# Two-layer context/latent backbone with mixed attention and gathered product-key experts

A Trainium2 kernel in raw Bass, and a series of changes to it. Each change is traced through the code, then its result is given.

`make_plan` builds one list of stages, in which background work (norms, projections, attention, expert picks) is woven with a stream of `quads`, each covering four expert slots. For every slot DVE forms a dot product in `dot`, ACT turns it into a weight in `weigh`, and the expert's value row is added by PE into `VSUM` for the first three slots of a quad and by DVE into `ACC` for the fourth. `EXPERT` is a ring of 8 slots: Pool reuses a slot only after `used_pe` or `used_dve` shows its last use, and `dot` waits for `landed[j]`. PSUM banks are handed over in numbered order, with `filled_a`/`emptied_a` and `filled_b`/`emptied_b` counting fills and evacuations on both sides. `DOT`, `GEL`, `WEI` and `DIAG` are ordered by `dots_ready`, `gelu_ready`, `wei_ready` and `diag_ready`, which count slots, `diag_ready` only those of PE.

## The inputs

The reference program's inputs, by name, type and shape:

~~~text
x: float32 [1, 256, 1024]
c: float32 [1, 1024]
ctx: float32 [1, 256, 1024]
c_ctx: float32 [1024]
norm_attn_g: float32 [2, 1024]
norm_ffn_g: float32 [2, 1024]
w_ada: float32 [2, 1024, 6144]
b_ada: float32 [2, 6144]
w_in: float32 [2, 1024, 2208]
mla_q_norm_g: float32 [2, 384]
mla_wq_up: float32 [2, 384, 512]
mla_wq_rope: float32 [2, 384, 256]
mla_kv_norm_g: float32 [2, 256]
mla_wk_up: float32 [2, 256, 512]
mla_wv_up: float32 [2, 256, 512]
diff_lambda: float32 [2, 4, 64]
diff_subnorm_g: float32 [2, 128]
w_out: float32 [2, 1024, 1024]
peer_wq: float32 [2, 1024, 2048]
peer_subkeys: float32 [2, 2, 128, 128]
peer_u: float32 [2, 16384, 1024]
peer_v: float32 [2, 16384, 1024]
final_norm_g: float32 [1024]
~~~

## The kernel

This version passes the check below. Parts that the changes do not touch are left out, as marked.

~~~python
import math
from contextlib import ExitStack
import concourse.bass as bass
from concourse import mybir
F32 = mybir.dt.float32
U32 = mybir.dt.uint32
ALU = mybir.AluOpType
ACT = mybir.ActivationFunctionType
AX_X = mybir.AxisListType.X
P = 128
D = 1024
KD = D // P
DEPTH = 2
TILES = 4
EPS = 1e-6
QR, KVR, RD = 384, 256, 32
MH, MD = 8, 64
MQ = MD + RD
DH, DD = 4, 64
PH, TOPK, NK = 8, 16, 128
SLOTS = PH * TOPK
W = 512
NA = 3
NB = 3
WSLOTS = 4
KP = 2
RING = 8
HB = 3
UNIT = 8
QUADS = SLOTS // 4
BY_PE = 3
AHEAD = 3
BOTH = (0, 1)
CTX, LAT = 0, 1
CHUNKS = {"cq": (0, 384), "kv": (384, 288), "qd": (672, 512), "kd": (1184, 512), "vd": (1696, 512)}
HALVES = ((0, KD // 2), (KD // 2, KD))
SC_M = MQ ** -0.5
SC_D = DD ** -0.5
LOWEST = -3.0e38
R_C, R_CC, R_NA, R_NF, R_QN, R_KN, R_SN = 0, 8, 16, 32, 48, 54, 58
ROWS = 60
MODS = 6 * KD
def lam_init(l):
    return 0.8 - 0.6 * math.exp(-0.3 * l)
def blocks_of(l, g):
    return [4 * l + 2 * g - (2 if l else 0) + t for t in range(2)]
def block_home(b):
    return (0, b) if b < 4 else (1, b - 2)
def front(l, g, ts=BOTH):
    full = not (l == DEPTH - 1 and g == CTX)
    out = [("stat", l, g, t, 1) for t in ts] + [("norm", l, g, t, 1) for t in ts]
# ... lines 52 to 67 left out
def attention(l, g, t):
    return [("attn", l, g, t, i) for i in range(-1, MH + DH + 1)] + [("hnorm", l, g, t), ("heads", l, g, t)]
def outward(l, g, ts):
    out = []
    for n in range(2):
        out += [("gates", l, g, n, ts)] + [("out", l, g, n, ts, half) for half in range(2)]
    out += [("stat", l, g, t, 2) for t in ts]
    for t in ts:
        out += [("norm", l, g, t, 2), ("back", l, g, t)]
    return out
def pick(l, g, ts):
    return [("pick", l, g, h, ts) for h in range(PH + 1)]
def modulation(l, n0, n1):
    out = []
    for n in range(n0, n1):
        out.append(("ada", l, n))
        if n > n0:
            out.append(("adat", l, n - 1))
    return out + [("adat", l, n1 - 1)]
# ... lines 87 to 93 left out
            continue
        to = done * len(second) // total
        out += second[at:to]
        at = max(at, to)
    return out + second[at:]
COST = {"stat": (30, 0), "norm": (40, 0), "in": (0, 35), "turn": (0, 10), "root": (5, 5), "up": (0, 25), "attn": (35, 0),
        "hnorm": (20, 0), "heads": (20, 0), "gates": (10, 0), "out": (0, 35), "back": (20, 0), "pick": (0, 85),
        "ada": (50, 0), "adat": (5, 0), "mod": (5, 0)}
PER_TILE = {"in": 4, "turn": 4, "root": 4, "up": 4, "out": 4, "pick": 4}
def cost(s):
    each, per_tile = COST[s[0]]
    return each + per_tile * (len(s[PER_TILE[s[0]]]) if s[0] in PER_TILE else 0)
def weave(placed, background, stream):
    out, at, done = [], 0, 0
    total = sum(cost(s) for s in background)
    seen = set(placed)
    def step():
        nonlocal at
        out.append(stream[at])
        seen.add(stream[at])
        at += 1
    def picked(s):
        if s[0] != "quads":
            return True
        l, tile = block_home(s[1])
        return any(("pick", l, tile // 2, s[2] // 4 + 1, ts) in seen for ts in (BOTH, (tile % 2,)))
    for n, s in enumerate(background):
        for c in needed(s):
            while c not in seen:
                step()
        out.append(s)
        done += cost(s)
        to = done * len(stream) // total
        while at < to and picked(stream[at]) and not (stream[at][0] == "close" and s[0] in ("in", "out") and s[-1] == 0):
            step()
        seen.add(s)
    out.append(("picked", len(placed)))
    while at < len(stream):
        assert picked(stream[at])
        step()
    return out
def needed(s):
    if s[0] == "stat" and s[1] > 0 and s[4] == 1:
        return [("close", 2 * s[2] + s[3])]
    if s[0] == "back":
        b = blocks_of(s[1], s[2])[s[3]]
        return [("close", b - HB)] if b >= HB else []
    return []
def spans(plan):
    out = []
    for s in plan:
        if s[0] == "quads" and out and out[-1][0] == "quads" and out[-1][1] == s[1] and out[-1][3] == s[2]:
            out[-1] = ("quads", s[1], out[-1][2], s[3])
        else:
            out.append(s)
    return out
def stream_of(b, first=0, last=QUADS):
    return [("quads", b, q, q + 1) for q in range(first, last)] + ([("close", b)] if last == QUADS else [])
def make_plan():
    plan = [("consts",)]
    plan += modulation(0, 0, 4) + [("mod", 0, 1)] + front(0, CTX, BOTH)
    plan += mingle(attention(0, CTX, 0), modulation(0, 4, 10)) + [("mod", 0, 2)] + outward(0, CTX, (0,))
    first = pick(0, CTX, (0,))
    plan += first[:2]
    rest = (mingle(attention(0, CTX, 1), modulation(0, 10, 12)) + outward(0, CTX, (1,)) + pick(0, CTX, (1,)) + front(0, LAT, BOTH)
            + attention(0, LAT, 0) + attention(0, LAT, 1) + outward(0, LAT, BOTH))
    picks = pick(0, LAT, BOTH)
    plan += weave(plan, first[2:] + rest + picks[:3], stream_of(0) + stream_of(1, 0, QUADS - AHEAD))
    picks = mingle(picks[3:], modulation(1, 0, 4)) + [("mod", 1, 1)]
    fronts = mingle(front(1, CTX, BOTH) + front(1, LAT, (0,)), modulation(1, 4, 12)) + [("mod", 1, 2)]
    plan += weave(plan, picks, stream_of(1, QUADS - AHEAD) + stream_of(2, 0, QUADS - 2 * AHEAD))
    plan += weave(plan, fronts, stream_of(2, QUADS - 2 * AHEAD) + stream_of(3))
    plan += front(1, LAT, (1,)) + attention(1, LAT, 0) + outward(1, LAT, (0,))
    first, picks = pick(1, LAT, (0,)), pick(1, LAT, (1,))
    plan += first[:2]
    rest = first[2:] + attention(1, LAT, 1) + outward(1, LAT, (1,)) + picks[:3]
    plan += weave(plan, rest, stream_of(4, 0, QUADS - AHEAD))
    plan += weave(plan, picks[3:], stream_of(4, QUADS - AHEAD) + [("last", 0)] + stream_of(5, 0, QUADS - 2 * AHEAD))
    plan += stream_of(5, QUADS - 2 * AHEAD) + [("last", 1)]
    at = {s: n for n, s in enumerate(plan)}
    for s in plan:
        for c in needed(s):
            assert at[c] < at[s], "a block is closed too late"
    return spans(plan)
PLAN = make_plan()
def late(plan):
    out = []
    for s in plan:
        if s[0] == "quads" and out and out[-1][0] not in ("quads", "close", "last"):
            out.insert(len(out) - 1, s)
        else:
            out.append(s)
    at = {s: n for n, s in enumerate(out)}
    for s in out:
        if s[0] == "quads":
            l, tile = block_home(s[1])
            ready = [at["pick", l, tile // 2, (s[3] - 1) // 4 + 1, ts] for ts in (BOTH, (tile % 2,))
                     if ("pick", l, tile // 2, (s[3] - 1) // 4 + 1, ts) in at]
            assert ready[0] < at[s], "quads before their pick"
    return out
FINAL_GAIN_AFTER = sum(s[0] == "norm" for s in PLAN[:PLAN.index(("norm", DEPTH - 1, CTX, 1, 1)) + 1])
def parts_of(q0, q1):
    out, q = [], q0
    while q < q1:
        m = (q1 - q) // 4 * 4
# ... lines 199 to 207 left out
def tmp_slot(name):
    return {"qd": 0, "kd": 2, "cq": 0, "kv": 2}[name]
def root_at(name, t):
    return (0 if name == "cq" else 2) + t
def slot_no(b, q, i=0):
    return b * SLOTS + q * 4 + i
class Ring:
    def __init__(self, banks):
        self.banks, self.n = banks, 0
    def next(self):
        self.n += 1
        return self.banks[(self.n - 1) % len(self.banks)], self.n
class Ticks:
    def __init__(self):
        self.n = {}
    def __call__(self, name):
        self.n[name] = self.n.get(name, 0) + 1
        return self.n[name]
    def so_far(self, name):
        return self.n.get(name, 0)
def backbone(nc, a, out):
    ctx = ExitStack()
    with ctx:
        def sb(name, shape, dt=F32):
            return ctx.enter_context(nc.sbuf_tensor(name, shape, dt))
        def sem(name):
            return ctx.enter_context(nc.semaphore(name))
        X = sb("X", [P, TILES, D])
        H2 = sb("H2", [P, HB, D])
        HT = sb("HT", [P, KD, 2 * P])
        KTM = sb("KTM", [MQ, MH, TILES * P])
        VM = sb("VM", [P, TILES, MH * MD])
        KTD = sb("KTD", [P, DH, TILES * P])
        VD = sb("VD", [P, TILES, DH * 2 * DD])
        QTM = sb("QTM", [MQ, MH, 2 * P])
        QTD = sb("QTD", [P, DH, 2 * P])
        EXPERT = sb("EXPERT", [P, RING, 2 * D])
        WT = sb("WT", [P, WSLOTS, KP, W])
        SCR = sb("SCR", [P, 4096])
        ACC = sb("ACC", [P, D])
        IDX = sb("IDX", [P, HB, SLOTS], U32)
        GATE = sb("GATE", [P, HB, SLOTS])
        FIX = sb("FIX", [P, 2, UNIT], U32)
        IDN = sb("IDN", [P, P])
        ONES = sb("ONES", [P, P])
        GD = sb("GD", [P, 4, P])
        DIAG = sb("DIAG", [P, BY_PE, P])
        COL = sb("COL", [P, 2, 2 * MODS])
        ST = sb("ST", [P, 2, KD])
        MROW = sb("MROW", [2, 2, W])
        MOD = sb("MOD", [P, DEPTH, MODS, 2])
        SKT = sb("SKT", [P, DEPTH * 2, P])
        LS = sb("LS", [P, 2 * DEPTH])
        LE = sb("LE", [P, 2 * DEPTH])
        LAM = sb("LAM", [P, DEPTH])
        SUBG = sb("SUBG", [P, DEPTH])
        ROPM = sb("ROPM", [P, 2, 2, RD])
        ROPD = sb("ROPD", [P, 2, 2, DD])
        IOTA = sb("IOTA", [P, TOPK])
        EPST = sb("EPST", [P, 1])
        KR = sb("KR", [P, 2, RD])
        SS = sb("SS", [P, 4])
        SQ = sb("SQ", [P, 4])
        RS = sb("RS", [P, 4])
        NS = sb("NS", [P, 1])
        NQ = sb("NQ", [P, 1])
        NR = sb("NR", [P, 1])
        MX = sb("MX", [P, 2, 2])
        NM = sb("NM", [P, 2, 2])
        SUM = sb("SUM", [P, 2, 2])
        INV = sb("INV", [P, 2, 2])
        SV = sb("SV", [P, 2, TOPK])
        SI = sb("SI", [P, 2, TOPK], U32)
        SIF = sb("SIF", [P, 2, TOPK])
        TS = sb("TS", [P, 2, TOPK])
        POS = sb("POS", [P, TOPK], U32)
        AB = sb("AB", [P, 2, TOPK], U32)
        ABF = sb("ABF", [P, 2, TOPK])
        PICK = sb("PICK", [P, 2, TOPK])
        TE = sb("TE", [P, 2, TOPK])
        NT = sb("NT", [P, 2])
        TSUM = sb("TSUM", [P, 2])
        TINV = sb("TINV", [P, 2])
        DOT = sb("DOT", [P, RING])
        GEL = sb("GEL", [P, 4])
        WEI = sb("WEI", [P, 4])
        SK = SCR[:, 0:DEPTH * 2 * P].rearrange("p (i n) -> p i n", n=P)
        LM = SCR[:, 512:1024].rearrange("p (l f n) -> p l f n", l=DEPTH, f=4)
        ROW = SCR[0:ROWS, 1024:1024 + P]
        BROW = SCR[0:2 * MODS, 1536:1536 + P]
        LT = SCR[:, 2048:2048 + 2 * DEPTH * DD].rearrange("p (i n) -> p i n", n=DD)
        XN = SCR[:, 0:2 * D].rearrange("p (t n) -> p t n", t=2)
        ROT = SCR[:, 0:W]
        TMP = SCR[:, D:D + 4 * W].rearrange("p (s n) -> p s n", s=4)
        ASM = SCR[:, D:4096].rearrange("p (s h n) -> p s h n", s=4, h=MH)
        PR = SCR[:, 0:2048].rearrange("p (r c n) -> p r c n", r=2, c=2)
        PT = SCR[:, 2048:3072].rearrange("p (r n) -> p r n", r=2)
        O = SCR[:, 3072:4096]
        YT = SCR[:, D:D + 2 * W].rearrange("p (s n) -> p s n", s=2)
        GROW = SCR[:, D + 2 * W:D + 3 * W]
        WK = SCR[:, D:D + 256].rearrange("p (c n) -> p c n", c=2)
        CAND = SCR[:, D + 256:D + 512]
        CANW = SCR[:, D + 512:D + 768]
        HOT = SCR[:, D + 1024:D + 1536].rearrange("p (c s n) -> p c s n", c=2, s=TOPK)
        QP = SCR[:, 3072:4096].rearrange("p (r c n) -> p r c n", r=2, c=2)
        banks_a = [ctx.enter_context(nc.psum_tensor(f"PA{i}", [P, W], F32)) for i in range(NA)]
        banks_b = [ctx.enter_context(nc.psum_tensor(f"PB{i}", [P, W], F32)) for i in range(NB)]
        VSUM = [ctx.enter_context(nc.psum_tensor(f"VS{i}", [P, W], F32)) for i in range(2)]
# ... lines 316 to 349 left out
        CONSTS = [(IDN[:, :], a["ident"]), (ROW[R_C:R_C + KD, :], a["c"].rearrange("b (k p) -> (b k) p", p=P)),
# ... lines 351 to 363 left out
        CONSTS_ALL = 16 * len(CONSTS)
# ... lines 365 to 405 left out
        def _(pool):
            def unit(b, u, par, fixed):
                n = u + b * (SLOTS // UNIT)
                def wait(s, v):
                    if not fixed:
                        pool.wait_ge(s, v)
                        pool.sem_inc(pool_step, 1)
                    elif v > 0:
                        pool.wait_ge(s, v)
                wait(used_pe, (n * 2 - 2) * BY_PE + 1)
                at = bass.ds(u * UNIT, UNIT) if not fixed else slice(u * UNIT, (u + 1) * UNIT)
                pool.tensor_copy(FIX[:, par, :], IDX[:, b % HB, at]).then_inc(fix_set, 1)
                wait(fix_set, n + 1)
                for j in range(UNIT):
                    if j % 4 < BY_PE:
                        wait(used_pe, (n * 2 - 2 + j // 4) * BY_PE + j % 4 + 1)
                    else:
                        wait(used_dve, n * 2 - 2 + j // 4 + 1)
# ... lines 424 to 440 left out
        def _(pe):
# ... lines 442 to 445 left out
            def release():
                while owed:
                    s, n, count = owed.pop()
                    pe.wait_ge(s, n)
                    pe.sem_inc(piece_used, count)
            def fill_a():
                bank, n = ra.next()
                if n > NA:
                    pe.wait_ge(emptied_a, n - NA)
                return bank
            def fill_b():
                bank, n = rb.next()
                if n > NB:
                    pe.wait_ge(emptied_b, n - NB)
                return bank
            def piece():
                n = npiece[0]
                npiece[0] += 1
                pe.wait_ge(piece_in[n % WSLOTS], 16 * (n // WSLOTS + 1))
                return WT[:, n % WSLOTS, :, :]
            def turn_tiles(bank, srcs, rows):
                for i, s in enumerate(srcs):
                    last = nc.tensor.transpose(bank[0:rows, i * P:(i + 1) * P], s, IDN[:, :])
                return last
            def consts(_):
                pe.wait_ge(consts_in, CONSTS_ALL)
                bank = fill_a()
                nc.tensor.transpose(bank[:, 0:ROWS], ROW, IDN[0:ROWS, 0:ROWS])
                nc.tensor.transpose(bank[:, P:P + 2 * MODS], BROW, IDN[0:2 * MODS, 0:2 * MODS]).then_inc(filled_a, 1)
                bank = fill_b()
                turn_tiles(bank, [SK[:, i, :] for i in range(4)], P).then_inc(filled_b, 1)
            def ada(stage):
                _, l, n = stage
                if n == 0:
                    pe.wait_ge(silu_done, 1)
                bank = fill_b()
                for k in range(KD):
# ... lines 483 to 491 left out
            def adat(stage):
                n = stage[2]
                pe.wait_ge(mrow_ready, tick("mrow"))
                bank = fill_a()
                for k in range(4):
                    last = nc.tensor.transpose(bank[:, 2 * k:2 * k + 2], MROW[:, n % 2, k * P:(k + 1) * P], IDN[0:2, 0:2])
                last.then_inc(filled_a, 1)
            def norm(stage):
                pe.wait_ge(xn_ready, tick("norm"))
                for half in range(2):
                    bank = fill_b()
                    turn_tiles(bank, [XN[:, stage[3], (4 * half + k) * P:(4 * half + k + 1) * P] for k in range(4)], P)\
                        .then_inc(filled_b, 1)
                held["ht", stage[3]] = rb.n
            def back(stage):
                t = stage[3]
                pe.wait_ge(emptied_b, held["ht", t])
                for half in range(2):
                    bank = fill_a()
                    turn_tiles(bank, [HT[:, 4 * half + k, t * P:(t + 1) * P] for k in range(4)], P).then_inc(filled_a, 1)
            def product(stage):
                kind, l, g, name, ts, half = stage
                n = CHUNKS[name][1] if kind == "in" else W
                if half == 0:
                    if kind == "out":
                        gate_rows()
                    pe.wait_ge(emptied_b, rb.n)
                    held["banks"] = [fill_a() for t in ts]
                    held["fills"] = ra.n
# ... lines 521 to 534 left out
            def gate_rows():
                pe.wait_ge(gd_ready, tick("gd"))
                bank = fill_a()
                for k in range(4):
                    last = nc.tensor.matmul(bank[:, k * P:(k + 1) * P], ONES[:, :], GD[:, k, :], start=True, stop=True)
                last.then_inc(filled_a, 1)
            def up(stage):
                _, l, g, what, ts = stage
                pe.wait_ge(emptied_b, rb.n)
                k0, kn, n = {"q": (0, 3, 512), "r": (0, 3, 256), "k": (3, 2, 512), "v": (3, 2, 512)}[what]
                banks = [fill_a() for t in ts]
# ... lines 546 to 558 left out
            def turn(stage):
                _, l, g, what, ts = stage
                for t in ts:
                    pe.wait_ge(tmp_ready, tick("tmp"))
                    if what in ("q", "k"):
                        src = ASM[:, (2 if what == "k" else 0) + t, :, :]
                        for half in range(2):
                            bank = fill_b()
                            turn_tiles(bank, [src[:, 4 * half + h, :] for h in range(4)], MQ).then_inc(filled_b, 1)
                    else:
                        src = TMP[:, tmp_slot(what) + t, :]
                        cols = {"qd": 4, "kd": 4, "cq": 3, "kv": 2}[what]
                        bank = fill_b()
                        turn_tiles(bank, [src[:, k * P:(k + 1) * P] for k in range(cols)], P).then_inc(filled_b, 1)
            def attn(stage):
                _, l, g, t, i = stage
                keys = 2 * P if g == CTX else 4 * P
                if i == -1:
                    pe.wait_ge(emptied_b, rb.n)
                    pe.wait_ge(emptied_a, ra.n)
                if i + 1 < MH + DH:
                    h = i + 1
                    for c in range(1 if h < MH else 2):
                        bank = fill_b()
                        if h < MH:
                            q, k = QTM[:, h, t * P:(t + 1) * P], KTM[:, h, 0:keys]
                        else:
                            q = QTD[64 * c:64 * c + 64, h - MH, t * P:(t + 1) * P]
                            k = KTD[64 * c:64 * c + 64, h - MH, 0:keys]
                        nc.tensor.matmul(bank[:, 0:keys], q, k, start=True, stop=True).then_inc(filled_b, 1)
                if i >= 1:
                    h = i - 1
                    bank = fill_a()
                    if h < MH:
                        pe.wait_ge(exp_ready, tick.so_far("heads") + 1)
                    else:
                        pe.wait_ge(mixed_ready, tick("mixed"))
                    tick("heads")
                    turn_tiles(bank, [PR[:, h % 2, 0, k * P:(k + 1) * P] for k in range(keys // P)], P)\
                        .then_inc(filled_a, 1)
                    turned = ra.n
                    bank = fill_a()
                    pe.wait_ge(emptied_a, turned)
                    v = VM[:, :, h * MD:(h + 1) * MD] if h < MH else VD[:, :, (h - MH) * P:(h - MH + 1) * P]
                    n = MD if h < MH else P
                    for k in range(keys // P):
                        last = nc.tensor.matmul(bank[:, 0:n], PT[:, h % 2, k * P:(k + 1) * P], v[:, k, :],
                                                start=(k == 0), stop=(k == keys // P - 1))
                    last.then_inc(filled_a, 1)
            held = {}
            def heads(stage):
                pe.wait_ge(o_ready, tick("o"))
                for half in range(2):
                    bank = fill_b()
                    turn_tiles(bank, [O[:, (4 * half + k) * P:(4 * half + k + 1) * P] for k in range(4)], P)\
                        .then_inc(filled_b, 1)
            def pick_(stage):
                _, l, g, h, ts = stage
                if h == 0:
                    pe.wait_ge(emptied_b, rb.n)
                if h < PH:
                    if h % 2 == 0:
# ... lines 621 to 633 left out
                if h >= 1:
                    pe.wait_ge(emptied_b, held[h - 1, 1])
                    for t in ts:
                        bank = fill_a()
# ... lines 638 to 640 left out
                        last.then_inc(filled_a, 1)
            def apply(no, i, j, first=False, last_one=False):
                pe.wait_ge(diag_ready, no + 1)
                for n in range(2):
                    ins = nc.tensor.matmul(VSUM[n][:, :], DIAG[:, i, :], EXPERT[:, j, D + n * W:D + (n + 1) * W],
                                           start=first, stop=last_one)
                ins.then_inc(used_pe, 1)
            def quads(stage):
                _, b, q0, q1 = stage
                release()
                for kind, v0, v1 in parts_of(q0, q1):
# ... lines 652 to 656 left out
                    else:
                        if v0 == 0 and b > 0:
                            pe.wait_ge(vsum_read, 2 * b)
                        for i in range(BY_PE):
                            apply((b * QUADS + v0) * BY_PE + i, i, (v0 % 2) * 4 + i, first=(v0 + i == 0),
                                  last_one=(v0 == QUADS - 1 and i == BY_PE - 1))
            def close(stage):
                for n in range(2):
                    gate_rows()
# ... lines 666 to 671 left out
        def _(act):
# ... lines 673 to 675 left out
            def link(ins):
                steps[0] += 1
                ins.then_inc(act_step, 1)
                act.wait_ge(act_step, steps[0])
            def from_b():
                bank, n = rb.next()
                act.wait_ge(filled_b, n)
                return bank
            def consts(_):
                bank = from_b()
                nc.scalar.copy(SKT[:, :, :].rearrange("p i n -> p (i n)"), bank[:, :]).then_inc(emptied_b, 1)
                act.wait_ge(cols_set, 1)
                nc.scalar.activation(ST[:, :, :].rearrange("p c k -> p (c k)"), COL[:, 0, 0:2 * KD], ACT.Silu)\
                    .then_inc(silu_done, 1)
                act.wait_ge(lam_sums, 2 * DEPTH)
                nc.scalar.activation(LE[:, :], LS[:, :], ACT.Exp).then_inc(lam_exps, 1)
            def ada(stage):
                bank = from_b()
                nc.scalar.copy(MROW[:, stage[2] % 2, :], bank[0:2, :]).then_inc(emptied_b, 1)
                act.wait_ge(emptied_b, rb.n)
                act.sem_inc(mrow_ready, 1)
            def mean_square(tile, place):
                link(nc.scalar.activation(place, X[:, tile, :], ACT.Square, accum_out=NS[:, :]))
                nc.scalar.activation(NQ[:, :], NS[:, :], ACT.Sqrt, scale=1.0 / D, bias=EPST[:, :]).then_inc(root_ready, 1)
            def stat(stage):
# ... lines 701 to 704 left out
                else:
                    act.wait_ge(x_ready[tile], 2 * l + (which == 2))
                mean_square(tile, XN[:, t, :])
                act.wait_ge(rs_ready, tick("norm"))
                nc.scalar.activation(XN[:, t, :], X[:, tile, :], ACT.Copy, scale=NR[:, :]).then_inc(xn_ready, 1)
            def norm(stage):
                _, l, g, t, which = stage
# ... lines 712 to 722 left out
            def root(stage):
                _, l, g, what, ts = stage
                act.wait_ge(ss_ready, tick("ss"))
                at = slice(root_at(what, ts[0]), root_at(what, ts[-1]) + 1)
                nc.scalar.activation(SQ[:, at], SS[:, at], ACT.Sqrt, scale=1.0 / (QR if what == "cq" else KVR),
                                     bias=EPST[:, :]).then_inc(sq_ready, 1)
# ... lines 729 to 765 left out
            def hnorm(stage):
                act.wait_ge(ss_ready, tick("ss"))
                nc.scalar.activation(SQ[:, :], SS[:, :], ACT.Sqrt, scale=1.0 / P, bias=EPST[:, :]).then_inc(sq_ready, 1)
            def heads(stage):
                _, l, g, t = stage
                for half in range(2):
                    bank = from_b()
                    src = bank[:, :].rearrange("p (h n) -> p h n", h=4)
                    dst = HT[:, 4 * half:4 * half + 4, t * P:(t + 1) * P]
                    if half == 0:
                        nc.scalar.copy(dst, src).then_inc(emptied_b, 1)
                    else:
                        nc.scalar.activation(dst, src, ACT.Copy, scale=SUBG[:, l:l + 1]).then_inc(emptied_b, 1)
            def pick_(stage):
                _, l, g, h, ts = stage
                if h < PH:
                    for c in range(2):
                        bank = from_b()
                        nc.scalar.copy(QP[:, h % 2, c, ts[0] * P:(ts[-1] + 1) * P], bank[:, ts[0] * P:(ts[-1] + 1) * P]).then_inc(emptied_b, 1)
                if h >= 1:
                    for t in ts:
                        act.wait_ge(top_ready, tick("top"))
                        nc.scalar.activation(TE[:, t, :], TS[:, t, :], ACT.Exp, bias=NT[:, t:t + 1],
                                             accum_out=TSUM[:, t:t + 1]).then_inc(topexp_ready, 1)
            def weigh(no, mine, i, j, gate):
                one = slice(i, i + 1)
                act.wait_ge(dots_ready, no + 1)
                nc.scalar.activation(GEL[:, one], DOT[:, j:j + 1], ACT.Gelu).then_inc(gelu_ready, 1)
                act.wait_ge(gelu_ready, no + 1)
                nc.scalar.activation(WEI[:, one], GEL[:, one], ACT.Copy, scale=gate).then_inc(wei_ready, 1)
                if i < BY_PE:
                    act.wait_ge(wei_ready, no + 1)
                    if not isinstance(mine, int) or mine >= BY_PE:
                        act.wait_ge(used_pe, mine - BY_PE + 1)
                    nc.scalar.activation(DIAG[:, i, :], IDN[:, :], ACT.Copy, scale=WEI[:, one]).then_inc(diag_ready, 1)
            def quads(stage):
                _, b, q0, q1 = stage
                for kind, v0, v1 in parts_of(q0, q1):
                    if kind == "loop":
                        with act.Fori(v0 // 4, v1 // 4) as four:
                            for i in range(16):
                                weigh(four * 16 + (b * SLOTS + i), four * (4 * BY_PE) + (b * QUADS + i // 4) * BY_PE + i % 4,
                                      i % 4, i % RING, GATE[:, b % HB, bass.ds(four * 16 + i, 1)])
                    else:
                        for i in range(4):
                            weigh(slot_no(b, v0, i), (b * QUADS + v0) * BY_PE + i, i, slot_no(b, v0, i) % RING,
                                  GATE[:, b % HB, v0 * 4 + i:v0 * 4 + i + 1])
            def last_(stage):
                t = stage[1]
                act.wait_ge(x_ready[2 + t], 4)
                tick("norm")
                mean_square(2 + t, XN[:, t, :])
            do = {"consts": consts, "ada": ada, "stat": stat, "norm": norm, "root": root, "turn": turn, "attn": attn,
                  "hnorm": hnorm, "heads": heads, "pick": pick_, "quads": quads, "last": last_}
            for stage in late(PLAN):
                if stage[0] in do:
                    do[stage[0]](stage)
        @block.vector
        def _(dve):
# ... lines 825 to 827 left out
            def link(ins):
                steps[0] += 1
                ins.then_inc(dve_step, 1)
                dve.wait_ge(dve_step, steps[0])
            def from_a():
                bank, n = ra.next()
                dve.wait_ge(filled_a, n)
                return bank
            def tt(o, x, y, op):
                return nc.vector.tensor_tensor(o, x, y, op)
            def consts(_):
# ... lines 839 to 846 left out
                nc.vector.tensor_scalar(SUBG[:, 1:2], COL[:, 0, R_SN + 1:R_SN + 2], 1.0 - lam_init(1), None, ALU.mult)\
                    .then_inc(emptied_a, 1)
                rb.next()
                for l in range(DEPTH):
                    for i in range(2):
                        nc.vector.tensor_tensor_reduce(out=LT[:, 2 * l + i, :], in0=LM[:, l, 2 * i, :], in1=LM[:, l, 2 * i + 1, :],
                                                       scale=1.0, scalar=0.0, op0=ALU.mult, op1=ALU.add,
                                                       accum_out=LS[:, 2 * l + i:2 * l + i + 1]).then_inc(lam_sums, 1)
                dve.wait_ge(lam_exps, 1)
                for l in range(DEPTH):
                    link(tt(LAM[:, l:l + 1], LE[:, 2 * l:2 * l + 1], LE[:, 2 * l + 1:2 * l + 2], ALU.subtract))
                    link(nc.vector.tensor_scalar(LAM[:, l:l + 1], LAM[:, l:l + 1], lam_init(l), None, ALU.add))
            def ada(stage):
                rb.next()
            def adat(stage):
                _, l, n = stage
                bank = from_a()
                tt(MOD[:, l, 4 * n:4 * n + 4, :], bank[:, 0:8].rearrange("p (k c) -> p k c", c=2),
                   COL[:, 1, l * MODS + 4 * n:l * MODS + 4 * n + 4].unsqueeze(2).to_broadcast([P, 4, 2]),
                   ALU.add).then_inc(emptied_a, 1)
            def mod(stage):
                _, l, which = stage
                dve.wait_ge(emptied_a, ra.n)
                at, r = (KD, R_NA) if which == 1 else (4 * KD, R_NF)
                m = MOD[:, l, at:at + KD, :]
# ... lines 872 to 875 left out
            def invert():
                dve.wait_ge(root_ready, tick("norm"))
                nc.vector.reciprocal(NR[:, :], NQ[:, :]).then_inc(rs_ready, 1)
                dve.wait_ge(rs_ready, tick.so_far("norm"))
            def stat(stage):
                invert()
            def norm(stage):
                rb.next()
                rb.next()
            def back(stage):
                _, l, g, t = stage
                b = blocks_of(l, g)[t]
                for half in range(2):
                    bank = from_a()
                    nc.vector.tensor_copy(H2[:, b % HB, half * W:(half + 1) * W], bank[:, :]).then_inc(emptied_a, 1)
                dve.wait_ge(emptied_a, ra.n)
            def rotate(dst, src, table, heads, width):
                def table_at(s, odd):
                    v = table[:, s, :].rearrange("p (n two) -> p n two", two=2)[:, :, odd]
                    return v.unsqueeze(1).to_broadcast([P, heads, width // 2])
# ... lines 896 to 902 left out
            def roots(at):
                dve.wait_ge(sq_ready, tick("sq"))
                link(nc.vector.reciprocal(RS[:, at], SQ[:, at]))
            def in_(stage):
# ... lines 907 to 909 left out
                if what in pend_free and pend_free[what] in turned:
                    dve.wait_ge(filled_b, turned[pend_free[what]])
                for t in ts:
                    bank = from_a()
                    tile = 2 * g + t
                    tmp = TMP[:, (0 if what == "vd" else tmp_slot(what)) + t, :]
                    if what == "vd":
                        nc.vector.tensor_copy(VD[:, tile, :], bank[:, :]).then_inc(emptied_a, 1)
                    elif what in ("qd", "kd"):
                        if g == LAT:
# ... lines 920 to 946 left out
            def free_a():
                dve.sem_inc(emptied_a, 1)
            pend_free = {"cq": "qd", "kv": "kd"}
            turned = {}
            def root(stage):
                _, l, g, what, ts = stage
                roots(slice(root_at(what, ts[0]), root_at(what, ts[-1]) + 1))
                for t in ts:
                    tmp = TMP[:, tmp_slot(what) + t, 0:QR if what == "cq" else KVR]
                    nc.vector.tensor_scalar(tmp, tmp, RS[:, root_at(what, t):root_at(what, t) + 1], None, ALU.mult)\
                        .then_inc(tmp_ready, 1)
            def turn(stage):
                _, l, g, what, ts = stage
                for t in range(len(ts) * (2 if what in ("q", "k") else 1)):
                    rb.next()
                turned[what] = rb.n
                if what == "kv":
                    turned.clear()
# ... lines 965 to 990 left out
            def attn(stage):
# ... lines 992 to 1002 left out
                if i >= 1:
                    bank = from_a()
                    nc.vector.tensor_copy(PT[:, (i - 1) % 2, 0:keys], bank[:, 0:keys]).then_inc(emptied_a, 1)
                if h < MH + DH:
                    dve.wait_ge(dve_step, steps[0])
# ... lines 1008 to 1019 left out
                if i >= 1:
                    h = i - 1
                    bank = from_a()
                    if h < MH:
                        nc.vector.tensor_scalar(O[:, h * MD:(h + 1) * MD], bank[:, 0:MD], INV[:, h % 2, 0:1], None,
                                                ALU.mult).then_inc(emptied_a, 1)
                    else:
                        at = MH * MD + (h - MH) * P
                        nc.vector.tensor_copy(O[:, at:at + P], bank[:, 0:P]).then_inc(emptied_a, 1)
            def hnorm(stage):
                dve.wait_ge(emptied_a, ra.n)
                od = O[:, MH * MD:D].rearrange("p (h n) -> p h n", h=DH)
                sq = PT[:, 0, :].rearrange("p (h n) -> p h n", h=DH)
                link(tt(sq, od, od, ALU.mult))
                nc.vector.tensor_reduce(SS[:, :], sq, AX_X, ALU.add).then_inc(ss_ready, 1)
                tick("ss")
                roots(slice(0, 4))
                tt(od, od, RS[:, :].unsqueeze(2).to_broadcast([P, DH, P]), ALU.mult).then_inc(o_ready, 1)
            def heads(stage):
                rb.next()
                rb.next()
            def diagonals(l, g, which, n):
                at = (2 if which == 1 else 5) * KD + 4 * n
                m = 1 - g
                tt(GD[:, :, :], IDN[:, :].unsqueeze(1).to_broadcast([P, 4, P]),
                   MOD[:, l, at:at + 4, m:m + 1].to_broadcast([P, 4, P]), ALU.mult).then_inc(gd_ready, 1)
            def gates(stage):
                _, l, g, n, ts = stage
                diagonals(l, g, 1, n)
            def out_(stage):
# ... lines 1050 to 1052 left out
                bank = from_a()
                nc.vector.tensor_copy(GROW, bank[:, :]).then_inc(emptied_a, 1)
                dve.wait_ge(emptied_a, ra.n)
                for t in ts:
                    bank = from_a()
                    x = X[:, 2 * g + t, n * W:(n + 1) * W]
                    tt(YT[:, t, :], bank[:, :], GROW, ALU.mult).then_inc(emptied_a, 1)
                    dve.wait_ge(emptied_a, ra.n)
                    ins = tt(x, x, YT[:, t, :], ALU.add)
                    if n == 1:
# ... lines 1063 to 1073 left out
            def mark(ins):
                steps[0] += 1
                ins.then_inc(dve_step, 1)
                return steps[0]
            def after(n):
                dve.wait_ge(dve_step, n)
# ... lines 1080 to 1129 left out
                both = mark(nc.vector.scalar_tensor_tensor(out=PICK[:, 0, :], in0=PICK[:, 0, :], scalar=float(NK),
                                                           in1=PICK[:, 1, :], op0=ALU.mult, op1=ALU.add))
                after(inverted)
                nc.vector.tensor_scalar(GATE[:, b % HB, at], TE[:, t, :], TINV[:, t:t + 1], None, ALU.mult)
                after(both)
                nc.vector.tensor_scalar(IDX[:, b % HB, at], PICK[:, 0, :], float(l * NK * NK), None, ALU.add)\
                    .then_inc(idx_ready[t], 1)
                dve.wait_ge(idx_ready[t], 8 * (b // 2) + h + 1)
            def dot(b, j, landing):
                dve.wait_ge(landed[j], landing * 16)
                nc.vector.tensor_tensor_reduce(out=EXPERT[:, j, 0:D], in0=EXPERT[:, j, 0:D], in1=H2[:, b % HB, :],
                                               scale=1.0, scalar=0.0, op0=ALU.mult, op1=ALU.add,
                                               accum_out=DOT[:, j:j + 1]).then_inc(dots_ready, 1)
            def apply(no, quad, j):
                dve.wait_ge(wei_ready, no + 1)
                if not isinstance(quad, int) or quad > 0:
                    dve.wait_ge(used_dve, quad)
                nc.vector.scalar_tensor_tensor(out=ACC[:, :], in0=EXPERT[:, j, D:2 * D], scalar=WEI[:, BY_PE:BY_PE + 1],
                                               in1=ACC[:, :], op0=ALU.mult, op1=ALU.add).then_inc(used_dve, 1)
            def quads(stage):
                _, b, q0, q1 = stage
                for kind, v0, v1 in parts_of(q0, q1):
                    if kind == "loop":
                        with dve.Fori(v0 // 4, v1 // 4) as four:
                            for i in range(16):
# ... lines 1155 to 1157 left out
                    else:
# ... lines 1159 to 1161 left out
                        for i in range(4):
                            no = slot_no(b, v0, i)
                            dot(b, no % RING, no // RING + 1)
                            if i == 0 and v0 > 0:
                                apply(no - 1, b * QUADS + v0 - 1, (no - 1) % RING)
            def close(stage):
                b = stage[1]
                l, tile = block_home(b)
                no = slot_no(b + 1, 0)
                apply(no - 1, (b + 1) * QUADS - 1, RING - 1)
                dve.wait_ge(used_dve, (b + 1) * QUADS)
                dve.wait_ge(used_pe, (b + 1) * QUADS * BY_PE)
                for n in range(2):
                    half = slice(n * W, (n + 1) * W)
# ... lines 1176 to 1183 left out
                    if n == 1:
                        ins.then_inc(x_ready[tile], 1)
                        dve.wait_ge(x_ready[tile], 2 * l + 2)
            def last_(stage):
                t = stage[1]
                invert()
                dve.wait_ge(fg_in, 16)
                x = X[:, 2 + t, :]
                nc.vector.scalar_tensor_tensor(out=x, in0=x, scalar=NR[:, :], in1=X[:, 0, :], op0=ALU.mult,
                                               op1=ALU.mult).then_inc(y_ready, 1)
# ... lines 1194 to 1199 left out
_INS = ["x", "c", "ctx", "c_ctx", "norm_attn_g", "norm_ffn_g", "w_ada", "b_ada", "w_in", "mla_q_norm_g", "mla_wq_up",
        "mla_wq_rope", "mla_kv_norm_g", "mla_wk_up", "mla_wv_up", "diff_lambda", "diff_subnorm_g", "w_out", "peer_wq",
        "peer_subkeys", "final_norm_g"]
def rope_table(np, width, seq=256, grid=64, base=10000.0):
    quarter = width // 4
    freq = (np.float32(base) ** (-np.arange(quarter, dtype=np.float32) / np.float32(quarter))).astype(np.float32)
    row = np.repeat(np.arange(seq // grid, dtype=np.float32), grid)
    col = np.tile(np.arange(grid, dtype=np.float32), seq // grid)
    ang = np.concatenate([row[:, None] * freq, col[:, None] * freq], axis=-1)
    cos = np.repeat(np.cos(ang), 2, axis=-1)
    sin = np.repeat(np.sin(ang), 2, axis=-1) * np.tile(np.array([-1.0, 1.0], np.float32), width // 2)
    return np.stack([cos, sin], axis=1).astype(np.float32)
def kernel(**inputs):
# ... lines 1213 to 1224 left out
    for name, arr in host.items():
        arr = np.ascontiguousarray(arr)
        arrays[f"in_{name}"] = arr
        aps[name] = nc.dram_tensor(f"in_{name}", arr.shape, mybir.dt.from_np(arr.dtype), kind="ExternalInput").ap()
    out = nc.dram_tensor("out_y", (1, 256, D), F32, kind="ExternalOutput").ap()
# ... lines 1230 to 1233 left out
~~~

## The check

Each version is built for the chip and then run in the instruction-level simulator with its race detector on. The run must end, and the outputs must be finite and agree with the reference within bounds. A version can fail by a data race (a PSUM bank conflict among them), a semaphore race, a deadlock, NaN or inf, wrong values, a read of memory that it has not written, or a refusal by the build. The simulator fills memory that was never written with NaN and refuses most reads of bytes that still belong to an earlier tile.

## Change 1, to the kernel above

~~~diff
--- before.py
+++ after.py
@@ -176,13 +176,22 @@
             assert at[c] < at[s], "a block is closed too late"
     return spans(plan)
 PLAN = make_plan()
+LEAD = 60
+def picked_before(stage, quads):
+    l, tile = block_home(quads[1])
+    return not (stage[:3] == ("pick", l, tile // 2) and tile % 2 in stage[4] and stage[3] >= (quads[3] - 1) // 4 + 1)
 def late(plan):
-    out = []
+    out, run = [], 0
     for s in plan:
-        if s[0] == "quads" and out and out[-1][0] not in ("quads", "close", "last"):
-            out.insert(len(out) - 1, s)
+        if s[0] == "quads":
+            at, jumped = len(out), 0
+            while run > 0 and jumped < LEAD and out[at - 1][0] in COST and picked_before(out[at - 1], s):
+                at, run, jumped = at - 1, run - 1, jumped + cost(out[at - 1])
+            out.insert(at, s)
+            run = 0
         else:
             out.append(s)
+            run += 1
     at = {s: n for n, s in enumerate(out)}
     for s in out:
         if s[0] == "quads":
@@ -288,7 +297,7 @@
         NT = sb("NT", [P, 2])
         TSUM = sb("TSUM", [P, 2])
         TINV = sb("TINV", [P, 2])
-        DOT = sb("DOT", [P, RING])
+        DOT = sb("DOT", [P, 4])
         GEL = sb("GEL", [P, 4])
         WEI = sb("WEI", [P, 4])
         SK = SCR[:, 0:DEPTH * 2 * P].rearrange("p (i n) -> p i n", n=P)
@@ -787,10 +796,10 @@
                         act.wait_ge(top_ready, tick("top"))
                         nc.scalar.activation(TE[:, t, :], TS[:, t, :], ACT.Exp, bias=NT[:, t:t + 1],
                                              accum_out=TSUM[:, t:t + 1]).then_inc(topexp_ready, 1)
-            def weigh(no, mine, i, j, gate):
+            def weigh(no, mine, i, gate):
                 one = slice(i, i + 1)
                 act.wait_ge(dots_ready, no + 1)
-                nc.scalar.activation(GEL[:, one], DOT[:, j:j + 1], ACT.Gelu).then_inc(gelu_ready, 1)
+                nc.scalar.activation(GEL[:, one], DOT[:, one], ACT.Gelu).then_inc(gelu_ready, 1)
                 act.wait_ge(gelu_ready, no + 1)
                 nc.scalar.activation(WEI[:, one], GEL[:, one], ACT.Copy, scale=gate).then_inc(wei_ready, 1)
                 if i < BY_PE:
@@ -805,10 +814,10 @@
                         with act.Fori(v0 // 4, v1 // 4) as four:
                             for i in range(16):
                                 weigh(four * 16 + (b * SLOTS + i), four * (4 * BY_PE) + (b * QUADS + i // 4) * BY_PE + i % 4,
-                                      i % 4, i % RING, GATE[:, b % HB, bass.ds(four * 16 + i, 1)])
+                                      i % 4, GATE[:, b % HB, bass.ds(four * 16 + i, 1)])
                     else:
                         for i in range(4):
-                            weigh(slot_no(b, v0, i), (b * QUADS + v0) * BY_PE + i, i, slot_no(b, v0, i) % RING,
+                            weigh(slot_no(b, v0, i), (b * QUADS + v0) * BY_PE + i, i,
                                   GATE[:, b % HB, v0 * 4 + i:v0 * 4 + i + 1])
             def last_(stage):
                 t = stage[1]
@@ -1139,7 +1148,7 @@
                 dve.wait_ge(landed[j], landing * 16)
                 nc.vector.tensor_tensor_reduce(out=EXPERT[:, j, 0:D], in0=EXPERT[:, j, 0:D], in1=H2[:, b % HB, :],
                                                scale=1.0, scalar=0.0, op0=ALU.mult, op1=ALU.add,
-                                               accum_out=DOT[:, j:j + 1]).then_inc(dots_ready, 1)
+                                               accum_out=DOT[:, j % 4:j % 4 + 1]).then_inc(dots_ready, 1)
             def apply(no, quad, j):
                 dve.wait_ge(wei_ready, no + 1)
                 if not isinstance(quad, int) or quad > 0:
~~~

The change lets `late` move a `quads` stage ahead of several background stages, until their cost reaches `LEAD`, and shrinks `DOT` to four columns, indexed by slot within the quad. Two things are to be checked: whether each column of `DOT` is read by the Gelu in `weigh` before `dot` rewrites it for the next quad, and whether the new `late` order leaves no wait cycle among the engines.

`dot` writes column `j % 4` of `DOT`, so slots `no - 4` and `no` share a column. In DVE's `quads` the call `dot(b, no % RING, no // RING + 1)` for `i == 0` comes before `apply(no - 1, ...)`, whose `wei_ready` wait covers the previous quad's Gelus. The `apply` already passed, in the previous quad, waited for `wei_ready` at `no - 4`, which covers slots through `no - 5`. The wait on `landed[j]` reaches back to a gather that waited in `unit` for `used_pe` of slot `no - 8`.

Both waits stop short of slot `no - 4`. `spans` joins neighbouring quads, and `late` can now set one right behind another, so two run back to back. The new quad's first write of column 0 then has no completion of the earlier write behind it. The Gelu of slot `no - 4` is equally unprotected, but ACT need not have reached it, so the two writes meet first.

In `late` the move ends at any stage outside `COST` and at the filling pick, so quads keep their own order; this does not decide. The writes of `DOT` stay unordered.

Verdict: it fails with a data race.

Result: the version failed with a data race.

~~~text
RaceCondition: Single-core race (core 0)
WRITE(DOT) without proper synchronization with prior op WRITE(DOT) which is DVE instruction #455, but this WRITE is only synchronized with DVE instructions through #454.
Prior Instruction I-14461 : DVE TENSOR_TENSOR_REDUCE wait:S[landed4]>=48 out=[dt.float32@EXPERT_set+8192:[[16384, 128], [1, 1024]], dt.float32@DOT_set:[[4, 128], [1, 1]]] in=[dt.float32@EXPERT_set+8192:[[16384, 128], [1, 1024]], dt.float32@H2_set:[[3072, 128], [1, 1024]], 0, 1] isa_opcode=174 verify=True op_name=TENSOR_TENSOR_REDUCE rd1_en=True subdim=0 shape=CustomDveShape.TTSS imm2=0.0 row=1 perf_max=0 stateful=False 
[cut]
~~~

## Change 2, to the kernel above

This one passes the check and is taken as given; a later change starts from it.

~~~diff
--- before.py
+++ after.py
@@ -103,6 +103,11 @@
 def cost(s):
     each, per_tile = COST[s[0]]
     return each + per_tile * (len(s[PER_TILE[s[0]]]) if s[0] in PER_TILE else 0)
+def picks_of(stage):
+    if stage[0] != "pick" or stage[3] == 0:
+        return []
+    _, l, g, h, ts = stage
+    return [blocks_of(l, g)[t] * QUADS + 4 * (h - 1) for t in ts]
 def weave(placed, background, stream):
     out, at, done = [], 0, 0
     total = sum(cost(s) for s in background)
~~~

## Change 3, to the kernel above

~~~diff
--- before.py
+++ after.py
@@ -176,13 +176,22 @@
             assert at[c] < at[s], "a block is closed too late"
     return spans(plan)
 PLAN = make_plan()
+LEAD = 60
+def picked_before(stage, quads):
+    l, tile = block_home(quads[1])
+    return not (stage[:3] == ("pick", l, tile // 2) and tile % 2 in stage[4] and stage[3] >= (quads[3] - 1) // 4 + 1)
 def late(plan):
-    out = []
+    out, run = [], 0
     for s in plan:
-        if s[0] == "quads" and out and out[-1][0] not in ("quads", "close", "last"):
-            out.insert(len(out) - 1, s)
+        if s[0] == "quads":
+            at, jumped = len(out), 0
+            while run > 0 and jumped < LEAD and out[at - 1][0] in COST and picked_before(out[at - 1], s):
+                at, run, jumped = at - 1, run - 1, jumped + cost(out[at - 1])
+            out.insert(at, s)
+            run = 0
         else:
             out.append(s)
+            run += 1
     at = {s: n for n, s in enumerate(out)}
     for s in out:
         if s[0] == "quads":
@@ -787,10 +796,10 @@
                         act.wait_ge(top_ready, tick("top"))
                         nc.scalar.activation(TE[:, t, :], TS[:, t, :], ACT.Exp, bias=NT[:, t:t + 1],
                                              accum_out=TSUM[:, t:t + 1]).then_inc(topexp_ready, 1)
-            def weigh(no, mine, i, j, gate):
+            def weigh(no, mine, i, gate):
                 one = slice(i, i + 1)
                 act.wait_ge(dots_ready, no + 1)
-                nc.scalar.activation(GEL[:, one], DOT[:, j:j + 1], ACT.Gelu).then_inc(gelu_ready, 1)
+                nc.scalar.activation(GEL[:, one], DOT[:, one], ACT.Gelu).then_inc(gelu_ready, 1)
                 act.wait_ge(gelu_ready, no + 1)
                 nc.scalar.activation(WEI[:, one], GEL[:, one], ACT.Copy, scale=gate).then_inc(wei_ready, 1)
                 if i < BY_PE:
@@ -805,10 +814,10 @@
                         with act.Fori(v0 // 4, v1 // 4) as four:
                             for i in range(16):
                                 weigh(four * 16 + (b * SLOTS + i), four * (4 * BY_PE) + (b * QUADS + i // 4) * BY_PE + i % 4,
-                                      i % 4, i % RING, GATE[:, b % HB, bass.ds(four * 16 + i, 1)])
+                                      i % 4, GATE[:, b % HB, bass.ds(four * 16 + i, 1)])
                     else:
                         for i in range(4):
-                            weigh(slot_no(b, v0, i), (b * QUADS + v0) * BY_PE + i, i, slot_no(b, v0, i) % RING,
+                            weigh(slot_no(b, v0, i), (b * QUADS + v0) * BY_PE + i, i,
                                   GATE[:, b % HB, v0 * 4 + i:v0 * 4 + i + 1])
             def last_(stage):
                 t = stage[1]
~~~

The change lets `late` move a `quads` stage ahead of several background stages, until their cost reaches `LEAD`, and makes `weigh` read `DOT` at the slot's place within its quad. Two things are to be checked: whether the column of `DOT` that `weigh` reads is the one `dot` wrote for that slot, and whether the new `late` order leaves no wait cycle among the engines.

`dot` writes `DOT[:, j:j + 1]`, with `j` the slot's place in the ring of 8, while `weigh` now reads `DOT[:, one]` at `i`, its place in the quad. In even quads the two agree. In an odd quad they differ by four: its first slot `no` is written to column 4, and its Gelu reads column 0, which slot `no - 4` wrote and slot `no + 4` will rewrite.

That Gelu waits for `dots_ready` at `no + 1`, which covers writes through slot `no` only. On DVE, `dot` for slot `no + 4` is the `i == 0` call of the next quad and precedes `apply(no + 3, ...)`, the call that waits for ACT's weights of this quad. Its `landed[j]` wait reaches back to `used_pe` of slot `no - 4`. With quads back to back, DVE can rewrite column 0 before ACT reads it, and these waits leave the pair unordered.

The column is also the wrong one, but wrong sums show only when outputs are compared, so the race is met first. In `late`, the loop ends at stages outside `COST` and at the filling pick, so quads keep their own order, but one can now stand right behind another, which is what the race needs.

Verdict: it fails with a data race.

Result: the version failed with a data race.

~~~text
RaceCondition: Single-core race (core 0)
READ(DOT) without proper synchronization with prior op WRITE(DOT) which is DVE instruction #464, but this READ is only synchronized with DVE instructions through #456.
Prior Instruction I-14472 : DVE TENSOR_TENSOR_REDUCE wait:S[landed0]>=64 out=[dt.float32@EXPERT_set:[[16384, 128], [1, 1024]], dt.float32@DOT_set:[[8, 128], [1, 1]]] in=[dt.float32@EXPERT_set:[[16384, 128], [1, 1024]], dt.float32@H2_set:[[3072, 128], [1, 1024]], 0, 1] isa_opcode=174 verify=True op_name=TENSOR_TENSOR_REDUCE rd1_en=True subdim=0 shape=CustomDveShape.TTSS imm2=0.0 row=1 perf_max=0 stateful=False 
Current Instruction I-8007 : ACT Activation wait:S[dots_ready]>=21 out=[dt.float32@GEL_set:[[4, 128], [1, 1]]] in=[dt.float32@DOT_set:[[8, 128], [1, 1]], 0, 1, 0] func=ActivationFunctionType.Gelu  update:S[gelu_ready]++1
~~~

## Change 4, to the kernel above

~~~diff
--- before.py
+++ after.py
@@ -586,25 +586,27 @@
                             q = QTD[64 * c:64 * c + 64, h - MH, t * P:(t + 1) * P]
                             k = KTD[64 * c:64 * c + 64, h - MH, 0:keys]
                         nc.tensor.matmul(bank[:, 0:keys], q, k, start=True, stop=True).then_inc(filled_b, 1)
-                if i >= 1:
-                    h = i - 1
+                if 0 <= i < MH + DH:
                     bank = fill_a()
-                    if h < MH:
+                    if i < MH:
                         pe.wait_ge(exp_ready, tick.so_far("heads") + 1)
                     else:
                         pe.wait_ge(mixed_ready, tick("mixed"))
                     tick("heads")
-                    turn_tiles(bank, [PR[:, h % 2, 0, k * P:(k + 1) * P] for k in range(keys // P)], P)\
+                    turn_tiles(bank, [PR[:, i % 2, 0, k * P:(k + 1) * P] for k in range(keys // P)], P)\
                         .then_inc(filled_a, 1)
-                    turned = ra.n
+                    pt_fill.append(ra.n)
+                if i >= 1:
+                    h = i - 1
                     bank = fill_a()
-                    pe.wait_ge(emptied_a, turned)
+                    pe.wait_ge(emptied_a, pt_fill.pop(0))
                     v = VM[:, :, h * MD:(h + 1) * MD] if h < MH else VD[:, :, (h - MH) * P:(h - MH + 1) * P]
                     n = MD if h < MH else P
                     for k in range(keys // P):
                         last = nc.tensor.matmul(bank[:, 0:n], PT[:, h % 2, k * P:(k + 1) * P], v[:, k, :],
                                                 start=(k == 0), stop=(k == keys // P - 1))
                     last.then_inc(filled_a, 1)
+            pt_fill = []
             held = {}
             def heads(stage):
                 pe.wait_ge(o_ready, tick("o"))
~~~

The change makes the tensor engine's `attn` transpose head `i` from `PR` in stage `i`, ahead of the value product of head `i - 1`, keeping fill numbers in `pt_fill`. Two things are to be checked: whether the order of `fill_a` calls matches the order in which the vector engine's `from_a` takes those banks, and whether `exp_ready` and `mixed_ready` can reach the awaited counts without a wait cycle.

In the changed `attn`, PE calls `fill_a` for the transpose of head 0 in stage 0, then in each of stages 1 to 11 for the transpose of head `i` and the value product of head `i - 1`. Counted from the start of the attention, fill 1 is transpose 0, 2 transpose 1, 3 product 0, 4 transpose 2, 5 product 1. DVE is unaltered: each stage from 1 on takes one bank into `PT[:, (i - 1) % 2, 0:keys]` and the next into `O`.

So fill 2, a transpose, goes to `O`, and fill 3, the product of head 0, is copied into `PT[:, 1, ...]`. Product 1 reads that half of `PT`, yet `pt_fill.pop(0)` makes it wait for the emptying of fill 2, and `fill_a` asks for 5 - `NA` = 2 as well. The copy waits only until fill 3 is filled, which PE signals before product 1. Read and write of that part of `SCR` are unordered.

For `exp_ready`, head `i` has its scores issued in stage `i - 1`, and each head awaits the same count. The race falls at head 1, ahead of the first `mixed_ready` wait at head 8; the misplaced `O` would show only in the final comparison.

Verdict: it fails with a data race.

Result: the version failed with a data race.

~~~text
RaceCondition: Single-core race (core 0)
WRITE(SCR) without proper synchronization with prior op READ(SCR) which is PE instruction #257, but this WRITE is only synchronized with PE instructions through #254.
Prior Instruction I-2244 :  PE Matmult wait:S[emptied_a]>=25 out=[dt.float32@PA0_set:[[512, 128], [1, 64]]] in=[dt.float32@VM_set+64:[[2048, 128], [1, 64]], dt.float32@SCR_set+2560:[[4096, 128], [1, 128]]] start_tensor_calc=True stop_tensor_calc=False tile_size=(128, 128) tile_position=(0, 0) 
Current Instruction I-13775 : DVE TensorCopy wait:S[filled_a]>=26 out=[dt.float32@SCR_set+2560:[[4096, 128], [1, 256]]] in=[dt.float32@PA1_set:[[512, 128], [1, 256]]]  update:S[emptied_a]++1
~~~

## Change 5, to the kernel above

~~~diff
--- before.py
+++ after.py
@@ -1139,7 +1139,7 @@
                 dve.wait_ge(landed[j], landing * 16)
                 nc.vector.tensor_tensor_reduce(out=EXPERT[:, j, 0:D], in0=EXPERT[:, j, 0:D], in1=H2[:, b % HB, :],
                                                scale=1.0, scalar=0.0, op0=ALU.mult, op1=ALU.add,
-                                               accum_out=DOT[:, j:j + 1]).then_inc(dots_ready, 1)
+                                               accum_out=DOT[:, j % 4:j % 4 + 1]).then_inc(dots_ready, 1)
             def apply(no, quad, j):
                 dve.wait_ge(wei_ready, no + 1)
                 if not isinstance(quad, int) or quad > 0:
~~~

The change makes `dot` write its sum to column `j % 4` of `DOT` instead of column `j`, leaving the buffer's size and its reader unaltered. Two things are to be checked: whether the column of `DOT` that `weigh` reads is the one `dot` wrote for that slot, and whether each column is read by the Gelu before `dot` writes it for the next quad.

`DOT` has `RING` = 8 columns, and `dot` now puts its sum in column `j % 4`, so its `accum_out` fills columns 0 to 3. `weigh` still receives `slot_no(b, v0, i) % RING`, or `i % RING` inside the loop, and its Gelu reads `DOT[:, j:j + 1]`. For slots 0 to 3 the two indices agree. For slot 4, the first of quad 1, `dot` writes column 0 and raises `dots_ready` to 5; the Gelu waits for 5, passes, and reads column 4, which `dot` has not written. The semaphore counts slots, not columns, so it cannot catch this.

At the second place, slots `no` and `no + 4` now share a column, and `dot` for a quad's first slot precedes the `apply` that waits for the previous quad's weights. That hazard needs quads between which DVE waits for no later ACT work. In the first `weave`, 62 stream entries are spread over a background costing more than 4,000, so a `pick` of cost 85, in which DVE reads the `TE` that ACT makes, separates quads 0 and 1. The unwritten column 4 is read already in quad 1 and is met first.

Verdict: it reads memory that it has not written, or goes out of bounds.

Result: the version read memory that it had not written, or went out of bounds.

~~~text
RuntimeError: Attempt to read data for sbuf tensor DOT (id: 62) accessed memory that's uninitialized
~~~

## Change 6, on top of change 2

~~~diff
--- before.py
+++ after.py
@@ -120,8 +120,10 @@
     def picked(s):
         if s[0] != "quads":
             return True
-        l, tile = block_home(s[1])
-        return any(("pick", l, tile // 2, s[2] // 4 + 1, ts) in seen for ts in (BOTH, (tile % 2,)))
+        at = (s[1] * QUADS + s[2] + AHEAD) // 4 * 4
+        if at >= 6 * QUADS or s[1] < 4 <= at // QUADS:
+            at = s[1] * QUADS + QUADS - 4
+        return any(at in picks_of(p) for p in seen if p[0] == "pick")
     for n, s in enumerate(background):
         for c in needed(s):
             while c not in seen:
~~~

The change makes `picked` in `weave` look for the `pick` stage covering the quad `AHEAD` places further on, falling back to the block's last pick at two boundaries. Two things are to be checked: whether that pick is in `seen` for every stage the closing assertion reaches, and whether the unguarded `step()` calls made for `needed` place no `quads` before the picks they rely on.

`at` rounds global quad `+ AHEAD` down to a multiple of 4, and the closing loop runs with the whole background in `seen`. In the first weave, block 0 asks for at most 32 and block 1, up to quad 28, for 60; all picks of both are there. In the second, block 1's tail asks for 64 and block 2, up to quad 25, for 92, after `picks[3:]`. In the third, block 3's tail would ask for 128, and `s[1] < 4 <= at // QUADS` turns it into 124. The fourth asks for at most 156, the fifth for 160 and at most 188. Each number is in some `picks_of`.

Unguarded steps occur where `needed` names a block still open. `back` of block 3 needs `close` 0; `first[2:]` opens that background, so block 0's picks precede. `stat` of layer 1's first latent tile needs `close` 2, and every pick of blocks 2 and 3 stands in the weaves before. Block 2's quads 29 to 31 ask only for block 3's first pick, 96, but they too come after all those picks. Every quad therefore follows its own pick.

Verdict: it passes the check.

Result: the version passed the check.
